# A change to a kernel

A Trainium2 kernel in raw Bass. Each change is traced through the code before it is run; then its result is given, and at the end why.

## The inputs

From the reference program:

~~~python
D_MODEL = 1024
BATCH = 1
SEQ = 2048
DEPTH = 1
N_GROUPS = 5
HEAD_DIM = 64
GROUP_HEADS = 4
GROUP_W = GROUP_HEADS * HEAD_DIM
MIX_W = N_GROUPS * GROUP_W
N_MEM = 256
CHUNK = 128
CONV_K = 4
RWKV_DECAY_RANK = 16
RWKV_A_RANK = 16
EPS = 1e-6
A_COLS = (GROUP_W, GROUP_W, GROUP_W)
B_COLS = (GROUP_W, GROUP_W, GROUP_W, GROUP_HEADS, GROUP_W)
C_COLS = (2 * GROUP_W, GROUP_W, GROUP_HEADS, GROUP_HEADS, GROUP_W, GROUP_W)
D_COLS = (GROUP_W, RWKV_DECAY_RANK, GROUP_W, GROUP_W, RWKV_A_RANK, GROUP_W)
M_COLS = (GROUP_W, GROUP_W)
GROUP_COLS = (sum(A_COLS), sum(B_COLS), sum(C_COLS), sum(D_COLS), sum(M_COLS))
D_W = sum(D_COLS)
IN_COLS = sum(GROUP_COLS)
CHUNK_2 = 64
Q_BLOCK = 128
A_HEADS = 4
A_HEAD_DIM = 128
A_WIDTH = A_HEADS * A_HEAD_DIM
A_KV_RANK = 128
IDX_HEADS = 8
IDX_DIM = 64
TOPK_MAX = 256
B_HEADS = 4
B_KEY_DIM = 128
B_VAL_DIM = 128
B_WIDTH = B_HEADS * B_VAL_DIM
B_FORGET = B_HEADS * B_KEY_DIM
D_MIX = A_WIDTH + B_WIDTH
REL_BUCKETS = 32
LN_EPS = 1e-5
def setup_inputs(seed=0):
    out = dict(first_inputs(seed))
    for name, value in second_inputs(seed + 1).items():
        if name != "x":
            out[name + "_2"] = value
    return out
def setup_inputs(seed=0):
    import zlib
    import numpy as np
    out = dict(_drawn_inputs(seed))
    spreads = {}
    factors = {'sgu_norm_g': 8.0,
     'sgu_b': 3.395,
     'fox_q_g': 8.0,
     'fox_k_g': 7.457,
     'mlstm_conv_b': 8.0,
     'mlstm_i_b': 200.0,
     'rwkv_w2': 6.671,
     'rwkv_a0': 6.269,
     'rwkv_k_k': 8.0,
     'rwkv_k_a': 2.684,
     'mem_norm_g': 8.0,
     'mem_q_g': 8.0,
     'mem_k_g': 8.0,
     'w_uk_2': 3.327,
     'w_uv_2': 2.875,
     'kv_norm_g_2': 8.0,
     'rel_bias_2': 8.0,
     'lb_logits_2': 4.684,
     'hgrn_norm_g_2': 17.855,
     'ln_b_2': 2.87}
    for name, (base, spread) in spreads.items():
        noise = np.random.default_rng([zlib.crc32(name.encode()), seed]).standard_normal(out[name].shape)
        drawn = base * np.exp(spread * noise) if base else spread * noise
        out[name] = jnp.asarray(drawn.astype(out[name].dtype))
    for name, factor in factors.items():
        out[name] = (out[name] * factor).astype(out[name].dtype)
    return out
~~~

## The kernel

This version passes the check below. Parts that the changes do not touch are left out, as marked.

~~~python
from contextlib import ExitStack, contextmanager
import numpy as np
import concourse.bass as bass
from concourse import mybir
F32 = mybir.dt.float32
F32R = mybir.dt.float32r
U32 = mybir.dt.uint32
I32 = mybir.dt.int32
U16 = mybir.dt.uint16
LN_EXP, TANH_EXP = "natural_log_exp_and_others", "exp_and_others"
SILU_TANH = "silu_and_others"
BF16 = mybir.dt.bfloat16
# ... lines 13 to 15 left out
P = 128
SEQ = 2048
TILES = SEQ // P
D_MODEL = 1024
KD = D_MODEL // P
# ... lines 21 to 39 left out
COLS2 = 3784
IDX_HEADS = 8
# ... lines 42 to 45 left out
PAD = 4
GROUP = 512
LEVELS = 7
BUCKETS = 32
TAB = 2560
NEAR = 512
def shape_constants():
    p = np.arange(P)[:, None]
    f = np.arange(P)[None, :]
    cols = [p == f, p <= f, p < f, p > f]
    for l in range(LEVELS):
        half = 1 << l
# ... lines 58 to 77 left out
def bucket_table():
    rel = np.arange(TAB) - (SEQ - 1)
    nb, max_dist = BUCKETS // 2, 256
# ... lines 81 to 88 left out
class Turns:
    HALF = 76
    def __init__(self, nc):
        self.sets = [[nc.alloc_semaphore(f"turn{a}_{n}") for n in range(self.HALF)] for a in range(2)]
# ... lines 93 to 96 left out
def step(nc, names):
    turns, names = nc.turns, names.split()
    own, before = turns.sets[turns.now], turns.ranges[1 - turns.now]
# ... lines 100 to 103 left out
        def _(sp):
            sp.sem_clear(before)
        yield block, type("Signals", (), dict(zip(names, own)))
        @block.gpsimd
        def _(pool):
            pool.drain()
class Buffers:
    def __init__(self, nc, ctx, phase):
        self._nc, self._ctx, self._phase = nc, ctx, phase
    def sb(self, name, shape, dt=F32):
        t = self._ctx.enter_context(self._nc.sbuf_tensor(f"{self._phase}_{name}", shape, dt))
        return t
    def ps(self, name, shape):
        t = self._ctx.enter_context(self._nc.psum_tensor(f"{self._phase}_{name}", shape, F32))
        return t
def together(engine, name, branches):
    at = []
    for n, branch in enumerate(branches):
        if name in branch:
            steps = branch[name](engine)
            place = next(steps, None)
            if place is not None:
                at.append([place, n, steps])
    while at:
        first = min(at, key=lambda b: (b[0], b[1]))
        place = next(first[2], None)
# ... lines 130 to 141 left out
def load(nc, name, pairs):
    with step(nc, "arrived") as (block, s):
        arrived = s.arrived
        @block.sync
        def _(sp):
            for dst, src in pairs:
                sp.dma_start(dst, src, allow_slow_non_contiguous=True).then_inc(arrived, 16)
            sp.wait_ge(arrived, 16 * len(pairs))
class Split:
# ... lines 151 to 182 stand in the diff
                for slot in range(4):
# ... lines 184 to 192 stand in the diff
                        for k in range(KD):
                            if t == 0:
                                pe.wait_ge(s.w_lo, KD * g + k + 1)
                            pe.matmul(sums, hT.hi[:, k, tile], wt.hi[:, k, 0:width], start=(k == 0), stop=False)
                            pe.matmul(sums, hT.hi[:, k, tile], wt.lo[:, k, 0:width], start=False, stop=False)
                            mm = pe.matmul(sums, hT.lo[:, k, tile], wt.hi[:, k, 0:width], start=False,
                                           stop=(k == KD - 1))
# ... lines 200 to 205 stand in the diff
                    eng.wait_ge(stored[m % 4], 16 * (m // 4))
                copy(stage[:, m % 4, 0:width], acc[:, m % 4, 0:width]).then_inc(copied[m % 2], 1)
# ... lines 208 to 221 stand in the diff
                for g, (n0, width) in enumerate(groups):
                    for k in range(KD):
# ... lines 224 to 232 stand in the diff
    pass
def spans(*ranges):
    return [(n, min(512, b - n)) for a, b in ranges for n in range(a, b, 512)]
UNITS = 6
REST = [[(0, 512)], [(512, 512)], [(1024, 512)], [(D_0, 512)], [(D_0 + 512, 512)], [(1536, 260), (D_0 + 1024, 32)]]
REST_STAGES = TILES * len(REST) // UNITS
REST_WEIGHTS = {0: 1, 1: 1, 3: 2, 4: 2, 6: 3, 7: 3, 8: 4, 9: 4, 11: 5, 12: 5}
REST_SIGNALS = "gt_in0 gt_in1 gt_in2 gw_in gw_hi gw_lo g_product ga_copied gd_copied g_stored0 g_stored1 "
def rest_buffers(B, w, hT, proj, big):
    b = Named()
    b.w_v, b.hT_d, b.proj, b.big = w.rearrange("(k p) n -> p k n", p=P), hT, proj, big
    b.raw = B.sb("graw", [P, KD // 2, 512])
    b.wt = [Split(B, f"gw{n}", [P, KD, 512]) for n in range(2)]
    b.hT = Split(B, "ghT", [P, 3, KD, P])
    b.stage = B.sb("gstage", [P, 2, 512])
# ... lines 248 to 250 left out
    for a, half in enumerate((b.hT.hi, b.hT.lo)):
        sp.dma_start(half[:, u % 3].bitcast(F32), b.hT_d[t, a]).then_inc(arrived, 16)
def rest_raw(b, sp, arrived, g, half):
    for k in range(KD // 2):
        at = 0
        for c0, width in REST[g]:
            sp.dma_start(b.raw[:, k, at:at + width], b.w_v[:, half * (KD // 2) + k, c0:c0 + width]).then_inc(arrived, 16)
            at += width
def rest_round(act, pool, b, g, half, hi, lo, arrived):
    wt, width = b.wt[g % 2], sum(wd for _, wd in REST[g])
    k0 = half * (KD // 2)
    if act:
        act.wait_ge(arrived, 16 * (KD // 2) * len(REST[g]))
        for k in range(KD // 2):
            act.activation(wt.hi[:, k0 + k, 0:width], b.raw[:, k, 0:width], ACT.Copy).then_inc(hi, 1)
    if pool:
        for k in range(KD // 2):
            pool.wait_ge(hi, k + 1)
            pool.tensor_tensor(wt.lo[:, k0 + k, 0:width], b.raw[:, k, 0:width], wt.hi[:, k0 + k, 0:width].bitcast(F32),
                               ALU.subtract).then_inc(lo, 1)
def stages_setup(nc, mb, qb, b, w, proj):
    with step(nc, "arrived w_in0 w_in1 w_hi pool_lo dve_lo t_in cleared") as (block, s):
        KH, wt = KD // 2, b.wt[0]
        w_in = (s.w_in0, s.w_in1)
        def lo(eng, n, done):
            eng.wait_ge(s.w_hi, n + 1)
            eng.tensor_tensor(wt.lo[:, n], b.raw[:, n % KH], wt.hi[:, n].bitcast(F32), ALU.subtract).then_inc(done, 1)
# ... lines 278 to 291 left out
        def _(act):
            act.preload_act_table_set(LN_EXP)
            for n in range(KD):
                if n % KH == 0:
                    act.wait_ge(w_in[n // KH], 16 * KH)
                act.activation(wt.hi[:, n], b.raw[:, n % KH], ACT.Copy).then_inc(s.w_hi, 1)
        @block.vector
        def _(dve):
            dve.memset(mb.state[:], 0.0).then_inc(s.cleared, 1)
            dve.memset(mb.m_prev[:], 0.0).then_inc(s.cleared, 1)
            dve.memset(mb.vx[:, :, :, HD:], 1.0).then_inc(s.cleared, 1)
            for n in range(1, KD, 2):
                lo(dve, n, s.dve_lo)
            dve.wait_ge(s.cleared, 3)
            dve.wait_ge(s.dve_lo, KH)
        @block.gpsimd
        def _(pool):
            for n in range(0, KD, 2):
                lo(pool, n, s.pool_lo)
            pool.wait_ge(s.pool_lo, KH)
def rest_products(b, s, stage):
# ... lines 313 to 316 left out
    half = int(REST_WEIGHTS.get(stage - 1) == g_next)
    at = lambda j, part: 0.005 + 0.97 * (j + part) / UNITS
    stored = (s.g_stored0, s.g_stored1)
    gt_in = (s.gt_in0, s.gt_in1, s.gt_in2)
    def sync(sp):
# ... lines 322 to 325 left out
        for j in range(UNITS):
# ... lines 327 to 333 left out
            n0 = 0
# ... lines 335 to 345 left out
    def tensor(pe):
        for j, u in enumerate(units):
            g = u // TILES
            wt, sums = b.wt[g % 2], b.big[:, 6 + j % 2, 0:sum(wd for _, wd in REST[g])]
# ... lines 350 to 362 left out
        width = sum(wd for _, wd in REST[u // TILES])
# ... lines 364 to 389 left out
    c.ident, c.upto, c.before, c.after, c.ones = (t[:, k] for k in (IDENT, UPTO, BEFORE, AFTER, ONES))
    return c
def tokens(ap, i, n, c0, c1, pad=0):
# ... lines 393 to 410 left out
    b.tp = B.ps("gtp", [P, HEADS, P])
# ... lines 412 to 421 left out
def sgu(c, B, s, proj, mixed, i):
# ... lines 423 to 443 left out
    def vector(dve):
# ... lines 445 to 458 left out
        for h in range(HEADS):
            cols = slice(h * HD, (h + 1) * HD)
# ... lines 461 to 480 left out
def memory_buffers(B, kv):
    MT = N_MEM // P
# ... lines 483 to 494 left out
PLACES = [0, 512, 1024, 1288]
MT = N_MEM // P
def first_projection(nc, c, w, consts, proj, spilled, kv):
    NT = MT + TILES
    with ExitStack() as ctx:
        B = Buffers(nc, ctx, "fp")
        ws = Split(B, "ws", [P, KD, PLACES[3] + 512])
        raw = B.sb("raw", [P, 4, 512])
        hT = Split(B, "hT", [P, 3, KD, P])
        xt = B.sb("xt", [P, 3, D_MODEL])
# ... lines 505 to 508 left out
        stage = B.sb("stage", [P, 4, 512])
# ... lines 510 to 513 left out
        acc = B.ps("acc", [P, 4, 512])
        tp = B.ps("tp", [P, 2, KD // 2, P])
# ... lines 516 to 519 left out
        with step(nc, "const_in eps_set gains_in zeroed zero_out x_in0 x_in1 x_in2 rs normed turned copied rounded rest "
# ... lines 521 to 523 left out
            x_in, spilt = (s.x_in0, s.x_in1, s.x_in2), (s.spilt0, s.spilt1, s.spilt2)
            w_in, stored = (s.w_in0, s.w_in1, s.w_in2, s.w_in3), (s.stored0, s.stored1, s.stored2, s.stored3)
            w_lo, copied = (s.pool_lo, s.dve_lo), (s.act_copied, s.dve_copied)
# ... lines 527 to 531 left out
            def _(sp):
                def rows(j):
                    if j >= 3:
                        sp.wait_ge(s.turned, 2 * (j - 2))
                    src = w['mem'][j * P:(j + 1) * P, :] if j < MT else w['x'][(j - MT) * P:(j - MT + 1) * P, :]
                    sp.dma_start(xt[:, j % 3], src).then_inc(x_in[j % 3], 16)
                def weights(n):
                    _, src, c0, width, j = slices[n]
                    if n >= 4:
                        sp.wait_ge(w_lo[n % 2], (n - 4) // 2 + 1)
                    sp.dma_start(raw[:, n % 4, 0:width], src[j * P:(j + 1) * P, c0:c0 + width]).then_inc(w_in[n % 4], 16)
# ... lines 543 to 584 left out
            def _(act):
# ... lines 586 to 595 left out
                def slice_hi(n):
                    place, _, _, width, j = slices[n]
# ... lines 598 to 813 left out
def fox_rwkv_and_gating(nc, c, w, proj, mixed):
    A = HD + 1
    with ExitStack() as ctx:
        B = Buffers(nc, ctx, "fox")
# ... lines 818 to 826 left out
        with ExitStack() as early:
            E = Buffers(nc, early, "foxq")
# ... lines 829 to 832 left out
                def _(sp):
                    g = sgu_setup_loads(ub, sp, s.sgu_in, w)
                    for dst, src in ((gq[:, 0], w['fox_q_g']), (gq[:, 1], w['fox_k_g']), (bf[:], w['fox_f_b'])):
                        sp.dma_start(dst, row(src)).then_inc(s.gains_in, 16)
                    n = fox_prepare_loads(pb, sp, s.ahead_in, proj, 0) + sgu_loads(ub, sp, s.ahead_in, proj, 0)
                    sp.wait_ge(s.sgu_in, g)
                    sp.wait_ge(s.gains_in, 48)
                    sp.wait_ge(s.ahead_in, n)
                @block.tensor
                def _(pe):
                    pe.wait_ge(s.sgu_in, 48)
                    for h in range(HEADS):
                        t = pe.transpose(ub.tp[:, h], ub.wt[:, h], c.ident)
                    t.then_inc(s.turned, 1)
                @block.vector
                def _(dve):
                    dve.memset(carry[:], 0.0).then_inc(s.cleared, 1)
                    dve.wait_ge(s.gains_in, 48)
                    dve.tensor_scalar(gq[:, 0], gq[:, 0], HD ** -0.5, None, ALU.mult).then_inc(s.scaled, 1)
                    dve.wait_ge(s.turned, 1)
                    dve.tensor_tensor(ub.wT[:], ub.tp[:], spread(c.upto, 1, HEADS), ALU.mult).then_inc(s.masked, 1)
# ... lines 854 to 859 left out
                    def _(sp):
                        together(sp, "sync", branches)
                    @block.scalar
                    def _(act):
                        together(act, "scalar", branches)
                    @block.vector
                    def _(dve):
                        together(dve, "vector", branches)
                    @block.tensor
                    def _(pe):
                        together(pe, "tensor", branches)
# ... lines 871 to 901 left out
                def _(act):
                    together(act, "scalar", branches)
                @block.vector
                def _(dve):
                    together(dve, "vector", branches)
                @block.tensor
                def _(pe):
                    together(pe, "tensor", branches)
# ... lines 910 to 940 left out
        n, before = turns[key]
# ... lines 942 to 962 left out
    def keep(act, h):
        for p, (x, wd) in enumerate(PIECES):
            n = h * NP + p
            yield at_turn(h, p) + 0.3 * pitch
            act.wait_ge(s.f_turned, n + 1)
            if n >= 2:
                act.wait_ge(s.f_weighed, n - 1)
            act.activation(pT[:, n % 2, 0:wd // P],
                           big[:, turns["T", h, p][0], 0:wd].rearrange("p (b t) -> p b t", t=P), ACT.Copy)\
               .then_inc(s.f_kept, 1)
# ... lines 973 to 1018 left out
    def turn(pe, h, p):
        x, wd = PIECES[p]
        n = take(pe, "T", h, p)
        for t in range(wd // P):
            m = pe.transpose(big[:, n, t * P:(t + 1) * P], L[:, h % 2, x + t * P:x + (t + 1) * P], c.ident)
        m.then_inc(s.f_turned, 1)
# ... lines 1025 to 1044 left out
    b.tp = E.ps("tp", [P, 2, HEADS, P])
# ... lines 1046 to 1055 left out
    aug, sq, ss, cum, tot, tp, carry, qT, kT, gq, fb = (b.aug, b.sq, b.ss, b.cum, b.tot, b.tp, b.carry, b.qT, b.kT,
                                                        b.gq, b.fb)
# ... lines 1058 to 1078 left out
        x2 = x.rearrange("p u a h d -> p u (a h d)")
# ... lines 1080 to 1151 left out
    b.nb = B.sb("nb", [P, HEADS])
    b.M = B.sb("M", [HEADS, P])
    b.nM = B.sb("nM", [HEADS, P])
    b.rows = B.sb("rows", [HEADS, 3, P])
# ... lines 1156 to 1169 left out
    for dst, src in pairs:
# ... lines 1171 to 1180 left out
    nb, cw = b.nb, b.cw
# ... lines 1182 to 1271 left out
    M, nM, rows, tok, cd, E, kw, inter, num, sq, ss = (b.M, b.nM, b.rows, b.tok, b.cd, b.E, b.kw, b.inter, b.num,
                                                       b.sq, b.ss)
# ... lines 1274 to 1398 left out
def memory_chunk(c, b, s, proj, t0, parity, more):
    MT = N_MEM // P
# ... lines 1401 to 1403 left out
    place = lambda h: 2 * (h % 2) + h // 2
    tq = big[:, 5, 0:2 * P].rearrange("p (j t) -> p j t", j=2)
    sc = big[:, 4:6].rearrange("p b (j t) -> p (b j) t", j=2)
    tp = big[:, 4:6].rearrange("p b (j m t) -> p (b j) m t", j=2, m=MT)
# ... lines 1408 to 1486 left out
def memory_and_mlstm(nc, c, w, proj, mixed, hT, kv):
    with ExitStack() as ctx:
        B = Buffers(nc, ctx, "mm")
# ... lines 1490 to 1495 left out
        def store(sp, s, t0, parity):
            sp.dma_start(mixed[bass.ds(t0, P), 2 * GW:3 * GW], mb.h[:, parity].rearrange("p h d -> p (h d)"))\
              .then_inc(s.stored, 16)
            sp.dma_start(mixed[bass.ds(t0, P), 4 * GW:5 * GW], qb.qz[:, parity, 0:GW]).then_inc(s.stored, 16)
            sp.wait_ge(s.stored, 32)
        def stage(t):
            t0, parity, front, back, more, before = t * P, t % 2, t + 1 < TILES, t >= 0, t + 2 < TILES, t >= 1
            rest = t + 1 < REST_STAGES
# ... lines 1504 to 1515 left out
                def _(sp):
                    if before:
                        store(sp, s, t0 - P, 1 - parity)
                    together(sp, "sync", branches)
                @block.gpsimd
                def _(pool):
                    together(pool, "gpsimd", branches)
                @block.scalar
                def _(act):
                    together(act, "scalar", branches)
                @block.vector
                def _(dve):
                    together(dve, "vector", branches)
                @block.tensor
                def _(pe):
                    together(pe, "tensor", branches)
# ... lines 1532 to 1535 left out
            def _(sp):
                store(sp, s, SEQ - P, 1)
# ... lines 1538 to 1557 left out
        for dst, src in pairs:
# ... lines 1559 to 1577 left out
    b.kn = B.sb("kn", [P, GW])
# ... lines 1579 to 1595 left out
def rwkv_front(c, B, s, proj, i):
# ... lines 1597 to 1601 left out
    loT, wa, kk, kn, sq, ss, ex, X, Pm = B.loT, B.wa, B.kk, B.kn, B.sq, B.ss, B.ex, B.X, B.Pm
# ... lines 1603 to 1648 left out
    def vector(dve):
# ... lines 1650 to 1695 left out
        for h in range(HEADS):
            yield (26 + 2 * h) / N
            dve.wait_ge(s.grams, h + 1)
            ps = B.big[:, h % 2].rearrange("p (b a t) -> p b a t", b=2, a=2)
# ... lines 1700 to 1791 left out
def rwkv_back(c, B, s, i):
# ... lines 1793 to 1800 left out
    def scalar(act):
# ... lines 1802 to 1810 left out
        act.activation(y.rearrange("p (j r) d -> p j r d", j=2), pairs(both), ACT.Copy).then_inc(s.ry_kept, 1)
# ... lines 1812 to 1846 left out
    def tensor(pe):
        yield 1 / N
        pe.wait_ge(s.s0_done, 1)
        for j in range(2):
            cols = slice(j * HD, (j + 1) * HD)
# ... lines 1852 to 1865 left out
        for j in range(2):
            cols = slice(j * HD, (j + 1) * HD)
# ... lines 1868 to 1870 left out
            for r in range(2):
                h = 2 * j + r
                pe.matmul(both[:, r, cols], G[:, 0, h, 0], U[:, h], start=False, stop=False)
                m = pe.matmul(both[:, r, cols], G[:, 1, h, 0], v[:, h], start=False, stop=True)
        m.then_inc(s.ry_ps, 1)
        yield 18 / N
        pe.wait_ge(s.ry_kept, 1)
        for j in range(2):
            dst = both[:, 0, j * P:(j + 1) * P]
            pe.matmul(dst, tl[:, 2, j * P:(j + 1) * P],
                      U[:, 2 * j:2 * j + 2].rearrange("p h d -> p (h d)"), start=True, stop=False)
            m = pe.matmul(dst, tl[:, 3, j * P:(j + 1) * P], x[:, D_V + j * P:D_V + (j + 1) * P],
                          start=False, stop=True)
# ... lines 1884 to 1902 stand in the diff
        if ln:
            gb = B.sb("gb", [P, 2, D_MODEL])
# ... lines 1905 to 2052 stand in the diff
                    xu = xt.rearrange("p (n c) -> p n c", n=2)
                    if not ln:
                        dve.tensor_tensor(xu, xu, acc[:, u % 2], ALU.add)
                        dve.drain().then_inc(s.added, 1)
                        dve.drain().then_inc(s.summed, 1)
                        continue
                    for n in range(2):
                        dve.scalar_tensor_tensor(out=xu[:, n], in0=xu[:, n], scalar=ALPHA, in1=acc[:, u % 2, n],
                                                 op0=ALU.mult, op1=ALU.add)
                    dve.drain().then_inc(s.added, 1)
                    for n in range(2):
                        dve.bn_stats(st[:, n], xu[:, n])
                    dve.drain()
                    dve.bn_aggr(ag[:], st[:].rearrange("p a b -> p (a b)"))
                    dve.drain().then_inc(s.vars, 1)
                    dve.wait_ge(s.rs, u + 1)
                    dve.tensor_scalar(xt, xt, ag[:, 0:1], ag[:, 1:2], ALU.subtract, ALU.mult)
                    dve.drain()
                    if u == 0:
                        dve.wait_ge(s.par_in, 32)
# ... lines 2073 to 2087 stand in the diff
HGRN_SIGNALS = ("hx_in hf_ahead sigs h_tanhs h_silus f_done logf turned_hq hq_kept turned_hk hk_kept sums b_kept pairs own_set "
                "diffs h_exps tilde picked e_in e_out ee_done ke_t ktok_done ho_ps up_ps sqd rs hy_done ")
BIAS_SIGNALS = "bias_in flipped flip_kept "
def bias_load(bias, s, table):
    def sync(sp):
        yield 0.003
        sp.dma_start(bias[:], bass.AP(tensor=table.tensor, offset=SEQ - NEAR, ap=[[1, P], [TAB, HEADS], [1, NEAR]]))\
          .then_inc(s.bias_in, 16)
# ... lines 2096 to 2123 left out
def index_scores(c, b, s, proj, big, k):
    W = (k + 1) * P
    iq, iw, iqT, rel, score = b.iq[:, k % 2], b.iw[:, k % 2], b.iqT, b.rel, b.score[:, k % 3]
    PIECES = [(x, min(512, W - x)) for x in range(0, W, 512)]
    NP = len(PIECES)
    TURNS = [(2 * j + r, x, wd) for j in range(IDX_HEADS // 2) for x, wd in PIECES for r in range(2)]
    first = 0.06
    place = lambda n: first + (0.96 - first) * n / (IDX_HEADS * NP + 1)
# ... lines 2132 to 2137 left out
    def vector(dve):
# ... lines 2139 to 2146 left out
        for n, (h, x, wd) in enumerate(TURNS):
# ... lines 2148 to 2157 left out
            d.then_inc(s.summed, 1)
# ... lines 2159 to 2161 left out
    def scalar(act):
        yield 0.04
        act.wait_ge(s.iq_turned, 1)
        act.activation(iqT[:].rearrange("p a t -> p (a t)"), big[:, 0], ACT.Copy).then_inc(s.iq_kept, 1)
# ... lines 2166 to 2190 left out
    b.hi = B.sb("hi", [P, SEQ], U16)
    b.lo = B.sb("lo", [P, 2, SEQ], U16)
# ... lines 2193 to 2195 left out
    b.kept = B.sb("kept", [P, 2, 3])
    b.counts = B.sb("counts", [P, 16])
    b.sums = B.sb("sums", [P, 16])
# ... lines 2199 to 2204 left out
        def _(dve):
            dve.memset(b.at[:, 2:3], -32767.5).then_inc(s.start_set, 1)
SELECT_SIGNALS = "low_found "
def upper_half(c, b, s, k):
    W = (k + 1) * P
    score = b.score[:, k % 3, 0:W]
    hi, lo, counts = b.hi[:, 0:W], b.lo[:, k % 2, 0:W], b.counts
# ... lines 2212 to 2251 left out
def lower_half(c, b, s, k):
    W = (k + 1) * P
    score, sel = b.score[:, k % 3, 0:W], b.sel[:, k % 2, 0:W]
    lo, signs, eq = b.lo[:, k % 2, 0:W], b.signs[:, 0:W], b.eq[:, 0:W]
# ... lines 2256 to 2258 left out
    sums, at, way = b.sums, b.at, b.way
# ... lines 2260 to 2329 left out
def attend(c, b, s, proj, big, k):
    H, R = 4, P
    W = (k + 1) * P
# ... lines 2333 to 2337 left out
    NP = len(PIECES)
# ... lines 2339 to 2356 left out
        n, before = turns[key if len(key) > 1 else key[0]]
# ... lines 2358 to 2397 left out
    def keep(act, h):
        for p, (x, wd) in enumerate(PIECES):
            n = h * NP + p
            yield at_turn(h, p) + 0.4 * pitch
            act.wait_ge(s.turned, n + 1)
            if n >= 2:
                act.wait_ge(s.weighed, n - 1)
            act.activation(pT[:, n % 2, 0:wd // P],
                           big[:, bank("T", h, p), 0:wd].rearrange("p (b t) -> p b t", t=P), ACT.Copy)\
               .then_inc(s.kept, 1)
# ... lines 2408 to 2477 left out
    def turn(pe, h, p):
        x, wd = PIECES[p]
        n = take(pe, "T", h, p)
        for t in range(wd // P):
            m = pe.transpose(big[:, n, t * P:(t + 1) * P], b.L[:, h % 2, x + t * P:x + (t + 1) * P], c.ident)
        m.then_inc(s.turned, 1)
# ... lines 2484 to 2538 left out
        def _(act):
            act.wait_ge(s.diffd, 1)
            act.activation(lb[:], lb[:], ACT.Exp).then_inc(s.expd, 1)
# ... lines 2542 to 2557 left out
        half = 1 << l
# ... lines 2559 to 2733 left out
def second_mixers(nc, c, w, proj, mix, table, onehot):
    H, R, KEEP = 4, 128, float(TOPK)
    with ExitStack() as ctx:
        B = Buffers(nc, ctx, "ds")
# ... lines 2738 to 2744 left out
        with ExitStack() as early:
            E = Buffers(nc, early, "dp")
# ... lines 2747 to 2777 left out
                def _(act):
                    act.wait_ge(s.squares, 1)
                    rstd(act, c, ss[:], R).then_inc(s.rs, 1)
# ... lines 2781 to 2795 left out
                def _(sp):
                    sp.wait_ge(s.bias_kept, 1)
                    sp.dma_start(table, tb[:]).then_inc(s.table_out, 16)
                    sp.wait_ge(s.table_out, 16)
# ... lines 2800 to 2809 left out
            def _(sp):
                n = index_loads(ib, sp, s.arrived, proj, TILES - 1) + attend_loads(ab, sp, s.arrived, proj, TILES - 1)
                n += hgrn_loads(hb, sp, s.arrived, proj, 0)
                sp.wait_ge(s.arrived, n)
        order = list(range(TILES - 1, -1, -1))
        for k in range(TILES + 4):
# ... lines 2816 to 2824 left out
            with step(nc, names) as (block, s):
# ... lines 2826 to 2840 left out
                def _(sp):
                    stores = 0
                    if k >= 4:
                        t = order[k - 4]
                        sp.dma_start(mix[t * P:(t + 1) * P, 0:512], ab.q[:, t % 2]).then_inc(s.stored, 16)
                        stores += 1
                    if 1 <= k <= TILES:
                        t = k - 1
                        sp.dma_start(mix[t * P:(t + 1) * P, 512:1024], hb.y[:, t % 2].rearrange("p h d -> p (h d)"))\
                          .then_inc(s.stored, 16)
                        stores += 1
                    if stores:
                        sp.wait_ge(s.stored, 16 * stores)
                    together(sp, "sync", branches)
                @block.gpsimd
                def _(pool):
                    together(pool, "gpsimd", branches)
                @block.scalar
                def _(act):
                    together(act, "scalar", branches)
                @block.vector
                def _(dve):
                    together(dve, "vector", branches)
                @block.tensor
                def _(pe):
                    together(pe, "tensor", branches)
def program(nc, t, consts, onehot, out):
    w = {n: (v[0] if v.shape[0] == 1 else v) for n, v in t.items()}
    out = out[0]
    def scratch(name, shape):
        return nc.dram_tensor(name, shape, F32, kind="Internal").ap()
    proj1, mixed1 = scratch("proj1", [SEQ + PAD, COLS1]), scratch("mixed1", [SEQ, MIX1])
    x2 = scratch("x2", [SEQ, D_MODEL])
    proj2, mixed2 = scratch("proj2", [SEQ, COLS2]), scratch("mixed2", [SEQ, D_MODEL])
    table = scratch("table", [HEADS, TAB])
    turned = nc.dram_tensor("turned", [TILES, 2, P, KD, P], F32, kind="Internal").ap()
    nc.turns = Turns(nc)
    with ExitStack() as ctx:
        c = constant_buffers(nc, ctx)
        with ExitStack() as own:
            kv = memory_values(Buffers(nc, own, "kv"))
            first_projection(nc, c, w, consts, proj1, turned, kv)
# ... lines 2883 to 2891 stand in the diff
INPUTS = """x mem norm_g w_in w_out sgu_norm_g sgu_w sgu_b fox_q_g fox_k_g fox_f_b mlstm_conv_w mlstm_conv_b
mlstm_i_b mlstm_f_b mlstm_out_g rwkv_mu rwkv_w0 rwkv_w2 rwkv_a0 rwkv_a2 rwkv_k_k rwkv_k_a rwkv_r_k rwkv_ln_g
mem_norm_g mem_w_kv mem_q_g mem_k_g w_in_2 w_uk_2 w_uv_2 kv_norm_g_2 rel_bias_2 lb_logits_2 hgrn_norm_g_2 w_o_2
ln_g_2 ln_b_2""".split()
def kernel(**inputs):
    import concourse.bacc as bacc
    from concourse.bass_utils import run_bass_kernel_spmd
    nc = bacc.Bacc("TRN2", target_bir_lowering=False, num_devices=1)
# ... lines 2900 to 2912 left out
~~~

## The check

Each version is built for the chip and then run in the instruction-level simulator with its race detector on. The run must end, and the outputs must be finite and agree with the reference within bounds. A version can fail by a data race, a semaphore race, a deadlock, NaN or inf, wrong values, a read of memory that it has not written, or a refusal by the build. The simulator fills memory that was never written with NaN and refuses most reads of bytes that still belong to an earlier tile.

## Change 1, to the kernel above

~~~diff
--- before.py
+++ after.py
@@ -151,32 +151,43 @@
     def __init__(self, B, name, shape):
         self.hi = B.sb(f"{name}_hi", shape, F32R)
         self.lo = B.sb(f"{name}_lo", shape, F32R)
-def gemm(nc, c, hT, w, out, groups, name, pad):
+def second_projection(nc, c, x, w, out, groups, raw):
     w_v = w.rearrange("(k p) n -> p k n", p=P)
     with ExitStack() as ctx:
-        B = Buffers(nc, ctx, name)
-        raw = B.sb("w", [P, KD, 512])
+        B = Buffers(nc, ctx, "g2")
+        hT = Split(B, "hT", [P, KD, SEQ])
+        xt = B.sb("xt", [P, 3, D_MODEL // 2])
+        tp = B.ps("tp", [P, 2, KD // 2, P])
         wt = Split(B, "ws", [P, KD, 512])
         stage = B.sb("stage", [P, 4, 512])
         acc = B.ps("acc", [P, 4, 512])
-        with step(nc, "w_in w_hi w_lo w_free product act_copied dve_copied stored0 stored1 stored2 stored3") \
+        with step(nc, "w_in w_hi w_lo w_free product act_copied dve_copied stored0 stored1 stored2 stored3 "
+                      "x_in0 x_in1 x_in2 turned x_hi x_lo") \
                 as (block, s):
             stored = (s.stored0, s.stored1, s.stored2, s.stored3)
-            copied = (s.act_copied, s.dve_copied)
+            copied, x_in = (s.act_copied, s.dve_copied), (s.x_in0, s.x_in1, s.x_in2)
             @block.sync
             def _(sp):
                 def weights(g):
                     n0, width = groups[g]
                     for k in range(KD):
-                        if g:
-                            sp.wait_ge(s.w_lo, KD * (g - 1) + k + 1)
+                        sp.wait_ge(s.w_lo, KD * (g - 1) + k + 1)
                         sp.dma_start(raw[:, k, 0:width], w_v[:, k, n0:n0 + width]).then_inc(s.w_in, 16)
-                weights(0)
+                def half_rows(v):
+                    t, c0 = v // 2, v % 2 * 512
+                    if v >= 3:
+                        sp.wait_ge(s.turned, v - 2)
+                    sp.dma_start(xt[:, v % 3], x[t * P:(t + 1) * P, c0:c0 + 512]).then_inc(x_in[v % 3], 16)
+                for v in range(5):
+                    half_rows(v)
                 for g, (n0, width) in enumerate(groups):
                     for t in range(TILES):
                         m = g * TILES + t
+                        if g == 0:
+                            for v in range(2 * t + 7 if t else 5, min(2 * t + 9, 2 * TILES)):
+                                half_rows(v)
                         sp.wait_ge(copied[m % 2], m // 2 + 1)
-                        sp.dma_start(out[pad + t * P:pad + (t + 1) * P, n0:n0 + width], stage[:, m % 4, 0:width])\
+                        sp.dma_start(out[t * P:(t + 1) * P, n0:n0 + width], stage[:, m % 4, 0:width])\
                           .then_inc(stored[m % 4], 16)
                         if t == 1 and g + 1 < len(groups):
                             weights(g + 1)
@@ -184,9 +195,23 @@
                     sp.wait_ge(stored[slot], 16 * TILES * len(groups) // 4)
             @block.tensor
             def _(pe):
+                def turn(t):
+                    for half in range(2):
+                        v = 2 * t + half
+                        pe.wait_ge(x_in[v % 3], 16 * (v // 3 + 1))
+                        if t:
+                            pe.wait_ge(s.x_lo, 2 * (t - 1) + half + 1)
+                        for k in range(4):
+                            m = pe.transpose(tp[:, half, k], xt[:, v % 3, k * P:(k + 1) * P], c.ident)
+                        m.then_inc(s.turned, 1)
+                turn(0)
                 for g, (n0, width) in enumerate(groups):
                     for t in range(TILES):
                         m = g * TILES + t
+                        if g == 0 and t + 1 < TILES:
+                            turn(t + 1)
+                        if g == 0:
+                            pe.wait_ge(s.x_lo, 2 * (t + 1))
                         if m >= 4:
                             pe.wait_ge(copied[m % 2], (m - 4) // 2 + 1)
                         tile, sums = slice(t * P, (t + 1) * P), acc[:, m % 4, 0:width]
@@ -200,6 +225,17 @@
                             if t == TILES - 1 and k < KD - 1:
                                 mm.then_inc(s.w_free, 1)
                         mm.then_inc(s.product, 1)
+            def tile_hi(act, t):
+                for half in range(2):
+                    act.wait_ge(s.turned, 2 * t + half + 1)
+                    act.activation(hT.hi[:, 4 * half:4 * half + 4, t * P:(t + 1) * P], tp[:, half], ACT.Copy)\
+                       .then_inc(s.x_hi, 1)
+            def tile_lo(dve, t):
+                for half in range(2):
+                    place = (slice(None), slice(4 * half, 4 * half + 4), slice(t * P, (t + 1) * P))
+                    dve.wait_ge(s.x_hi, 2 * t + half + 1)
+                    dve.tensor_tensor(hT.lo[place], tp[:, half], hT.hi[place].bitcast(F32), ALU.subtract)\
+                       .then_inc(s.x_lo, 1)
             def copy_out(eng, copy, m, width):
                 eng.wait_ge(s.product, m + 1)
                 if m >= 4:
@@ -208,14 +244,19 @@
             @block.scalar
             def _(act):
                 for g, (n0, width) in enumerate(groups):
-                    act.wait_ge(s.w_in, 16 * KD * (g + 1))
+                    if g:
+                        act.wait_ge(s.w_in, 16 * KD * g)
                     for k in range(KD):
                         if g and k < KD - 1:
                             act.wait_ge(s.w_free, (KD - 1) * (g - 1) + k + 1)
                         elif g:
                             act.wait_ge(s.product, TILES * g)
                         act.activation(wt.hi[:, k, 0:width], raw[:, k, 0:width], ACT.Copy).then_inc(s.w_hi, 1)
+                        if g == 0 and k in (4, 7):
+                            tile_hi(act, (k - 4) // 3)
                     for t in range(0, TILES, 2):
+                        for u in (t + 2, t + 3) if g == 0 and t + 3 < TILES else ():
+                            tile_hi(act, u)
                         copy_out(act, lambda o, i: act.activation(o, i, ACT.Copy), g * TILES + t, width)
             @block.vector
             def _(dve):
@@ -224,9 +265,16 @@
                         dve.wait_ge(s.w_hi, KD * g + k + 1)
                         dve.tensor_tensor(wt.lo[:, k, 0:width], raw[:, k, 0:width],
                                           wt.hi[:, k, 0:width].bitcast(F32), ALU.subtract).then_inc(s.w_lo, 1)
+                        if g == 0 and k in (4, 7):
+                            tile_lo(dve, (k - 4) // 3)
+                    if g == 0:
+                        tile_lo(dve, 2)
                     if g:
                         copy_out(dve, dve.tensor_copy, g * TILES - 1, groups[g - 1][1])
                     for t in range(1, TILES - 1, 2):
+                        for u in (t + 2, t + 3) if g == 0 else ():
+                            if u < TILES:
+                                tile_lo(dve, u)
                         copy_out(dve, dve.tensor_copy, g * TILES + t, width)
                 copy_out(dve, dve.tensor_copy, TILES * len(groups) - 1, groups[-1][1])
 class Named:
@@ -1884,19 +1932,18 @@
         m.then_inc(s.st_ps, 1)
     return {"scalar": scalar, "vector": vector, "tensor": tensor}
 ALPHA = 2.0 ** 0.25
-def project_out(nc, c, mix, w_out, x_old, x_out, name, turned_out=None, ln=None):
+def project_out(nc, c, mix, w_out, x_old, x_out, name, ln=None, ahead=()):
     K = mix.shape[1] // P
     KB = [(k, min(4, K - k)) for k in range(0, K, 4)]
     nb = len(KB)
+    def passed(u, b):
+        return 2 * b + u + 1 if u < 2 else (nb - 1) * u + b + 1
     with ExitStack() as ctx:
         B = Buffers(nc, ctx, name)
-        wo = B.sb("wo", [P, K if not ln else 2, D_MODEL])
-        if ln:
-            ws = Split(B, "ws", [P, K, D_MODEL])
-            mS = Split(B, "mS", [P, K, P])
-        m = B.sb("m", [P, K * P])
         x = B.sb("x", [P, 3, D_MODEL])
-        mT = mS.hi if ln else B.sb("mT", [P, K, P])
+        ws = Split(B, "ws", [P, K, D_MODEL])
+        mS = Split(B, "mS", [P, 2, K, P])
+        m = B.sb("m", [P, 2, K * P])
         tp = B.ps("tp", [P, nb, 4, P])
         acc = B.ps("acc", [P, 2, 2, 512])
         loads = []
@@ -1905,148 +1952,131 @@
             st = B.sb("st", [P, 2, 6])
             ag = B.sb("ag", [P, 2])
             loads += [(gb[:, 0], row(ln[0])), (gb[:, 1], row(ln[1]))]
-        else:
-            tq = B.ps("tq", [P, 4, P])
-        with step(nc, "w_in0 w_in1 w_in2 par_in m_in x_in0 x_in1 x_in2 turned kept passed prod added summed vars rs "
-                      "stored0 stored1 stored2 x_turned x_hi x_lo w_hi w_lo kept_lo wa_in wb_in") as (block, s):
+        with step(nc, "w_in0 w_in1 w_in2 w_hi w_lo par_in ahead_in m_in0 m_in1 x_in0 x_in1 x_in2 turned kept kept_lo "
+                      "passed prod added summed vars rs stored0 stored1 stored2") as (block, s):
             x_in, stored = (s.x_in0, s.x_in1, s.x_in2), (s.stored0, s.stored1, s.stored2)
-            w_in = (s.w_in0, s.w_in1, s.w_in2)
-            w_v = w_out.rearrange("(k p) n -> p k n", p=P)
+            w_in, m_in = (s.w_in0, s.w_in1, s.w_in2), (s.m_in0, s.m_in1)
             @block.sync
             def _(sp):
+                def columns(u):
+                    if u >= 2:
+                        sp.wait_ge(s.turned, nb * (u - 1))
+                    sp.dma_start(m[:, u % 2], mix[u * P:(u + 1) * P, :]).then_inc(m_in[u % 2], 16)
+                def rows(u):
+                    if u >= 3:
+                        sp.wait_ge(stored[u % 3], 16 * (u // 3))
+                    sp.dma_start(x[:, u % 3], x_old[u * P:(u + 1) * P, :]).then_inc(x_in[u % 3], 16)
                 def store(u):
                     sp.wait_ge(s.summed, u + 1)
                     sp.dma_start(x_out[u * P:(u + 1) * P, :], x[:, u % 3]).then_inc(stored[u % 3], 16)
+                columns(0)
+                for k in range(K):
+                    if k >= 3:
+                        sp.wait_ge(s.w_lo, k - 2)
+                    sp.dma_start(x[:, k % 3], w_out[k * P:(k + 1) * P, :]).then_inc(w_in[k % 3], 16)
+                    if k == 0:
+                        columns(1)
+                sp.wait_ge(s.w_lo, K)
+                rows(0)
+                rows(1)
+                columns(2)
+                rows(2)
+                for dst, src in loads:
+                    sp.dma_start(dst, src).then_inc(s.par_in, 16)
                 for u in range(TILES):
-                    if u:
-                        sp.wait_ge(s.turned, nb * u)
-                    sp.dma_start(m[:], mix[u * P:(u + 1) * P, :]).then_inc(s.m_in, 16)
-                    if u == 0:
-                        for k in range(0 if ln else K):
-                            sp.dma_start(wo[:, k], w_v[:, k]).then_inc(w_in[k // 4], 16)
-                        for k in range(K if ln else 0):
-                            if k >= 2:
-                                sp.wait_ge(s.w_lo, k - 1)
-                            sp.dma_start(wo[:, k % 2], w_v[:, k]).then_inc((s.wa_in, s.wb_in)[k % 2], 16)
-                    if u >= 3:
-                        store(u - 3)
-                        sp.wait_ge(stored[u % 3], 16 * (u // 3))
-                        if not ln:
-                            sp.wait_ge(s.x_turned, 2 * (u - 2))
-                    sp.dma_start(x[:, u % 3], x_old[u * P:(u + 1) * P, :]).then_inc(x_in[u % 3], 16)
-                    if u == 1:
-                        for dst, src in loads:
-                            sp.dma_start(dst, src).then_inc(s.par_in, 16)
-                for u in range(TILES - 3, TILES):
+                    if u + 3 < TILES:
+                        columns(u + 3)
                     store(u)
+                    if u + 3 < TILES:
+                        rows(u + 3)
+                    if u == 4:
+                        for dst, src in ahead:
+                            sp.dma_start(dst, src).then_inc(s.ahead_in, 16)
                 for slot in range(3):
                     sp.wait_ge(stored[slot], 16 * len(range(slot, TILES, 3)))
+                if ahead:
+                    sp.wait_ge(s.ahead_in, 16 * len(ahead))
             @block.tensor
             def _(pe):
                 def turn(u):
-                    pe.wait_ge(s.m_in, 16 * (u + 1))
+                    pe.wait_ge(m_in[u % 2], 16 * (u // 2 + 1))
                     for b, (k0, kn) in enumerate(KB):
                         if u:
-                            pe.wait_ge(s.kept_lo if ln else s.kept, nb * (u - 1) + b + 1)
+                            pe.wait_ge(s.kept_lo, nb * (u - 1) + b + 1)
                         for k in range(kn):
-                            t = pe.transpose(tp[:, b, k], m[:, (k0 + k) * P:(k0 + k + 1) * P], c.ident)
+                            t = pe.transpose(tp[:, b, k], m[:, u % 2, (k0 + k) * P:(k0 + k + 1) * P], c.ident)
                         t.then_inc(s.turned, 1)
-                def multiply(u, b):
-                    k0, kn = KB[b]
-                    pe.wait_ge(s.kept_lo if ln else s.kept, nb * u + b + 1)
-                    if u == 0 and not ln:
-                        pe.wait_ge(w_in[b], 16 * kn)
-                    if u >= 2 and b == 0:
-                        pe.wait_ge(s.added, u - 1)
+                def products(u, k):
+                    for n in range(2):
+                        cols, sums = slice(n * 512, (n + 1) * 512), acc[:, u % 2, n]
+                        pe.matmul(sums, mS.hi[:, u % 2, k], ws.hi[:, k, cols], start=(k == 0), stop=False)
+                        pe.matmul(sums, mS.hi[:, u % 2, k], ws.lo[:, k, cols], start=False, stop=False)
+                        t = pe.matmul(sums, mS.lo[:, u % 2, k], ws.hi[:, k, cols], start=False, stop=(k == K - 1))
+                    return t
+                turn(0)
+                turn(1)
+                for b, (k0, kn) in enumerate(KB):
+                    if b == nb - 1:
+                        turn(2)
+                    pe.wait_ge(s.kept_lo, nb + b + 1)
                     for k in range(k0, k0 + kn):
-                        if ln and u == 0:
-                            pe.wait_ge(s.w_lo, k + 1)
-                        for n in range(2 if ln else 0):
-                            cols, sums = slice(n * 512, (n + 1) * 512), acc[:, u % 2, n]
-                            pe.matmul(sums, mS.hi[:, k], ws.hi[:, k, cols], start=(k == 0), stop=False)
-                            pe.matmul(sums, mS.hi[:, k], ws.lo[:, k, cols], start=False, stop=False)
-                            t = pe.matmul(sums, mS.lo[:, k], ws.hi[:, k, cols], start=False, stop=(k == K - 1))
-                        for n in range(0 if ln else 2):
-                            t = pe.matmul(acc[:, u % 2, n], mT[:, k], wo[:, k, n * 512:(n + 1) * 512],
-                                          start=(k == 0), stop=(k == K - 1))
-                    t.then_inc(s.passed if b < nb - 1 else s.prod, 1)
-                def turn_x(u, half):
-                    pe.wait_ge(s.summed, u + 1)
-                    if 2 * u + half:
-                        pe.wait_ge(s.x_lo, 2 * u + half)
-                    for k in range(4):
-                        t = pe.transpose(tq[:, k], x[:, u % 3, (4 * half + k) * P:(4 * half + k + 1) * P], c.ident)
-                    t.then_inc(s.x_turned, 1)
-                turn(0)
-                for u in range(TILES):
+                        pe.wait_ge(s.w_lo, k + 1)
+                        for u in range(2):
+                            t = products(u, k)
+                            if k == k0 + kn - 1:
+                                t.then_inc(s.passed if b < nb - 1 else s.prod, 1)
+                for u in range(2, TILES):
                     if u + 1 < TILES:
                         turn(u + 1)
-                    for b in range(nb):
-                        multiply(u, b)
-                        if not ln and u and b < 2:
-                            turn_x(u - 1, b)
-                if not ln:
-                    turn_x(TILES - 1, 0)
-                    turn_x(TILES - 1, 1)
+                    pe.wait_ge(s.added, u - 1)
+                    for b, (k0, kn) in enumerate(KB):
+                        pe.wait_ge(s.kept_lo, nb * u + b + 1)
+                        for k in range(k0, k0 + kn):
+                            t = products(u, k)
+                        t.then_inc(s.passed if b < nb - 1 else s.prod, 1)
             @block.scalar
             def _(act):
-                def keep(u, b):
-                    act.wait_ge(s.turned, nb * u + b + 1)
-                    if u and b < nb - 1:
-                        act.wait_ge(s.passed, (nb - 1) * (u - 1) + b + 1)
-                    elif u:
-                        act.wait_ge(s.prod, u)
-                    k0, kn = KB[b]
-                    act.activation(mT[:, k0:k0 + kn], tp[:, b, 0:kn], ACT.Copy).then_inc(s.kept, 1)
-                def round_x(u, half):
-                    act.wait_ge(s.x_turned, 2 * u + half + 1)
-                    act.activation(turned_out.hi[:, 4 * half:4 * half + 4, u * P:(u + 1) * P], tq[:], ACT.Copy)\
-                       .then_inc(s.x_hi, 1)
+                def keep(u):
+                    for b, (k0, kn) in enumerate(KB):
+                        act.wait_ge(s.turned, nb * u + b + 1)
+                        if u >= 2 and b < nb - 1:
+                            act.wait_ge(s.passed, passed(u - 2, b))
+                        elif u >= 2:
+                            act.wait_ge(s.prod, u - 1)
+                        act.activation(mS.hi[:, u % 2, k0:k0 + kn], tp[:, b, 0:kn], ACT.Copy).then_inc(s.kept, 1)
                 if ln:
                     act.preload_act_table_set(LN_EXP)
-                for b in range(nb):
-                    keep(0, b)
-                for k in range(K if ln else 0):
-                    act.wait_ge((s.wa_in, s.wb_in)[k % 2], 16 * (k // 2 + 1))
-                    act.activation(ws.hi[:, k], wo[:, k % 2], ACT.Copy).then_inc(s.w_hi, 1)
+                keep(0)
+                for k in range(K):
+                    act.wait_ge(w_in[k % 3], 16 * (k // 3 + 1))
+                    act.activation(ws.hi[:, k], x[:, k % 3], ACT.Copy).then_inc(s.w_hi, 1)
+                    if k == 0:
+                        keep(1)
                 for u in range(TILES):
-                    for b in range(nb):
-                        if u + 1 < TILES:
-                            keep(u + 1, b)
-                        if not ln and u and b < 2:
-                            round_x(u - 1, b)
+                    if u + 2 < TILES:
+                        keep(u + 2)
                     if ln:
                         act.wait_ge(s.vars, u + 1)
                         act.activation(ag[:, 1:2], ag[:, 1:2], ACT.Ln, bias=c.eps[:, 1:2])
                         act.drain()
                         act.activation(ag[:, 1:2], ag[:, 1:2], ACT.Exp, scale=-0.5).then_inc(s.rs, 1)
-                if not ln:
-                    round_x(TILES - 1, 0)
-                    round_x(TILES - 1, 1)
             @block.vector
             def _(dve):
-                def rest_x(u):
-                    for half in range(2):
-                        place = (slice(None), slice(4 * half, 4 * half + 4), slice(u * P, (u + 1) * P))
-                        dve.wait_ge(s.x_hi, 2 * u + half + 1)
-                        dve.tensor_tensor(turned_out.lo[place], tq[:], turned_out.hi[place].bitcast(F32),
-                                          ALU.subtract).then_inc(s.x_lo, 1)
-                def rest_m(u, b):
-                    dve.wait_ge(s.kept, nb * u + b + 1)
-                    if u and b < nb - 1:
-                        dve.wait_ge(s.passed, (nb - 1) * (u - 1) + b + 1)
-                    elif u:
-                        dve.wait_ge(s.prod, u)
-                    k0, kn = KB[b]
-                    dve.tensor_tensor(mS.lo[:, k0:k0 + kn], tp[:, b, 0:kn], mS.hi[:, k0:k0 + kn].bitcast(F32),
-                                      ALU.subtract).then_inc(s.kept_lo, 1)
-                for b in range(nb if ln else 0):
-                    rest_m(0, b)
+                def rest(u):
+                    for b, (k0, kn) in enumerate(KB):
+                        dve.wait_ge(s.kept, nb * u + b + 1)
+                        dve.tensor_tensor(mS.lo[:, u % 2, k0:k0 + kn], tp[:, b, 0:kn],
+                                          mS.hi[:, u % 2, k0:k0 + kn].bitcast(F32), ALU.subtract).then_inc(s.kept_lo, 1)
+                rest(0)
+                for k in range(K):
+                    dve.wait_ge(s.w_hi, k + 1)
+                    dve.tensor_tensor(ws.lo[:, k], x[:, k % 3], ws.hi[:, k].bitcast(F32), ALU.subtract)\
+                       .then_inc(s.w_lo, 1)
+                    if k == 0:
+                        rest(1)
                 for u in range(TILES):
-                    for b in range(nb if ln and u + 1 < TILES else 0):
-                        rest_m(u + 1, b)
-                    if not ln and u:
-                        rest_x(u - 1)
+                    if u + 2 < TILES:
+                        rest(u + 2)
                     dve.wait_ge(x_in[u % 3], 16 * (u // 3 + 1))
                     dve.wait_ge(s.prod, u + 1)
                     xt = x[:, u % 3]
@@ -2073,15 +2103,6 @@
                     dve.tensor_tensor(xt, xt, gb[:, 0], ALU.mult)
                     dve.drain()
                     dve.tensor_tensor(xt, xt, gb[:, 1], ALU.add).then_inc(s.summed, 1)
-                if not ln:
-                    rest_x(TILES - 1)
-            if ln:
-                @block.gpsimd
-                def _(pool):
-                    for k in range(K):
-                        pool.wait_ge(s.w_hi, k + 1)
-                        pool.tensor_tensor(ws.lo[:, k], wo[:, k % 2], ws.hi[:, k].bitcast(F32), ALU.subtract)\
-                            .then_inc(s.w_lo, 1)
 INDEX_SIGNALS = "iq_ahead iq_scaled iq_turned iq_kept dots relus summed "
 ATTEND_SIGNALS = ("q_ahead g_in silus q_turned q_kept ql_ps ql_kept biased logits added maxed exps turned kept weighed "
                   "o_kept o_ps y_done ")
@@ -2883,9 +2904,10 @@
             memory_and_mlstm(nc, c, w, proj1, mixed1, turned, kv)
         fox_rwkv_and_gating(nc, c, w, proj1, mixed1)
         with ExitStack() as own:
-            hT = Split(Buffers(nc, own, "second"), "hT", [P, KD, SEQ])
-            project_out(nc, c, mixed1, w['w_out'], w['x'], x2, "po", turned_out=hT)
-            gemm(nc, c, hT, w['w_in_2'], proj2, spans((0, COLS2)), "g2", 0)
+            raw, w_v = Buffers(nc, own, "second").sb("raw", [P, KD, 512]), w['w_in_2'].rearrange("(k p) n -> p k n", p=P)
+            project_out(nc, c, mixed1, w['w_out'], w['x'], x2, "po",
+                        ahead=[(raw[:, k], w_v[:, k, 0:512]) for k in range(KD)])
+            second_projection(nc, c, x2, w['w_in_2'], proj2, spans((0, COLS2)), raw)
         second_mixers(nc, c, w, proj2, mixed2, table, onehot)
         project_out(nc, c, mixed2, w['w_o_2'], x2, out, "pf", ln=(w['ln_g_2'], w['ln_b_2']))
     nc.sync.sem_clear(nc.turns.ranges[1 - nc.turns.now])
~~~

### Trace

1. The hunks in order.
- `gemm` becomes `second_projection`. `raw` is passed in; the function owns `hT`, `xt` (3 slots), `tp` (2 banks) and semaphores `x_in0..2 turned x_hi x_lo`. The sync queue gains `half_rows` and loses `weights(0)`.
- PE gains `turn(t)`; ACT and DVE gain `tile_hi` and `tile_lo`.
- `project_out` loses `wo`, `mT`, `tq` and the turned output. It gains split weights on both calls, two-slot `mS` and `m`, weights staged in `x`, `ahead`, and tiles 0 and 1 multiplied together. The gpsimd block goes.
- `program` allocates `raw` first, passes `ahead`, then calls `second_projection` on `x2`.

2. Space.
Old peak per partition in the first call: hT 131072, wo 40960, m 5120, x 12288, mT 5120 = 194560 bytes.
New `second_projection`: raw 16384, hT 131072, xt 6144, ws 32768, stage 8192 = 194560 bytes, exactly the old peak. The constants are added to both.
New first `project_out` (K = 10): raw 16384, x 12288, ws 81920, mS 20480, m 10240 = 141312. With `ln` (K = 8) it is about 108 KiB.
PSUM: nb = 3 gives 3 + 4 = 7 banks; the second projection takes 2 + 4. The 23 or fewer signals stay under `HALF = 76`. Space closes.

3. Weight staging in `project_out`.
DMA k goes to `x[:, k % 3]` after `w_lo >= k - 2`, so k = 3 waits for DVE's subtraction of k = 0, which itself followed `w_hi` 1. Slot sharing is safe, and one `w_in` semaphore never has two DMAs in flight. ACT waits 16*(k//3+1): k = 9 needs 64 on `w_in0`, from loads 0, 3, 6, 9.
Does w_lo depend on products? ACT runs keep(0), k = 0, keep(1); DVE runs rest(0), k = 0, rest(1). turn(1) needs `kept_lo` 1..3 from rest(0), and `columns(1)` is issued right after load 0. No product is involved, so `w_lo` reaches 10. Then `rows(0)` may overwrite slot 0: `sp.wait_ge(s.w_lo, K)` closes it.

4. First block on PE, nb = 3.
turn(2) precedes b = 2 and needs `m_in0 >= 32` (columns(2)), issued after `w_lo >= 10` and `turned >= 3`. It also needs `kept_lo` 4..6 from rest(1). All are reachable.
`passed` counts: b = 0 gives 1, 2; b = 1 gives 3, 4. The helper gives passed(0,b) = 1, 3 and passed(1,b) = 2, 4. Tile 2 gives 5, 6 and 2*2+b+1 = 5, 6. With nb = 2: 1, 2, then 3 = 1*2+0+1. These match.
Interleaved groups for tiles 0 and 1 use acc banks 0-1 and 2-3. By the Trainium skill's PSUM page, `first_mm` clears only its own bank's bits, so the two open groups do not disturb each other. The transposes use other banks.

5. Reuse of `mS`.
keep(2) chunk b overwrites slot 0 after passed 1, 3, and the last chunk after `prod >= 1`. Those increments sit on the last of the hi and lo products of that chunk, and the TensorE page says matmuls complete in program order. rest(2) has no `passed` wait of its own, but its `kept` wait follows ACT's, so the lo half is ordered too.

6. Steady loop, `project_out`.
PE u = 2: turn(3) needs columns(3), issued at sync u = 0 after `turned >= 6`, and rest(2), whose last chunk needs only prod 1. Then `added >= 1`, which DVE gives after prod 1.
Middle, turn(8) at PE u = 7: columns(8) is issued at sync u = 5, after store(4) and rows(7). store(4) needs summed 5, thus prod 5, already past. rows(7) waits `stored[1] >= 32`, met by store(4).
Last: columns(15), store(12), rows(15) at u = 12; PE u = 15 has no turn and waits added 14. ACT's loop stops keep at tile 15, DVE's likewise. Final stored waits are 96, 80, 80, matching 6, 5, 5 tiles.

7. PSUM conflicts there. turn(u) into bank b waits for `kept_lo` of the previous tile, which follows both ACT's and DVE's reads. DVE reads acc slot u%2 after prod u+1 while PE writes the other slot; PE returns only after `added`, sent from a DVE drain. No bank meets two engines.

8. `ln` path: x slots hold rows only after the weights are consumed. `par_in` totals 32. The `ag` exchange with ACT still goes vars, rs; ACT's keep(u+2) precedes vars u+1 and DVE's rest(u+2) precedes its statistics, so neither waits in a circle.

9. `raw` for group 0: who writes it? Eight DMAs in `ahead` at u == 4, then `sp.wait_ge(s.ahead_in, 16 * len(ahead))` = 128 before the step ends. Columns 0:512 equal the first span. In the next function ACT drops the g = 0 wait and for g uses 16*KD*g; weights(1) contributes 128. weights(g) waits `w_lo` KD*(g-1)+k+1, so refilling raw follows both readers. `x2` is complete in DRAM by the stored waits. The step's inner barrier lines are left out, but work is handed from step to step by them throughout.

10. `half_rows`: initial 0..4, t = 0 gives 5..8, t = 1 gives 9, 10, t = 12 gives 31. All 32 are covered once. Slot v waits turned v-2, the completion of half v-3; PE waited for that half's full 16, so `x_in` has one DMA at a time.

11. Does the second projection's start lock?
v = 8 waits turned 6, meaning turn(2), which is in PE trip 1 after product 0. turn(1) needs x_lo 2 (DVE after k = 4); turn(2) needs x_lo 4 (after k = 7). ACT's tile_hi(0), tile_hi(1) stand at the same places. Product 0 needs only w_lo 8 and x_lo 2. No store is needed.
ACT t = 0: tile_hi(2), tile_hi(3). turn(3) needs x_lo 6, from `tile_lo(dve, 2)` before the DVE copy loop, and v = 7 is already issued. DVE t = 1: tile_lo(3), tile_lo(4), then copy 1. tile_hi(4) follows ACT's copy 0; v = 9 follows store 0. It closes.

12. Middle, ACT t = 6: tile_hi(8), tile_hi(9), copy 6. turn(9) needs products through 7 (copy 3 done), x_lo of tile 8 (DVE t = 5), and v = 19, sent at sync t = 6 after store 5. Copy 5 follows tile_lo(8), whose tile_hi(8) needs v = 17, sent at sync t = 5 after store 4. No cycle. Last: ACT t = 12 takes 14, 15; DVE t = 13 takes 15 and skips 16. All tiles are rounded once.

13. Layout and operands: half v's transpose k lands in `tp[:, half, k]` and goes to `hT[:, 4*half+k, tile]`, matching the contraction row. Each tp half is 512 fp32, one bank. DVE takes one PSUM input only. GpSimd is no longer used, and it never touched PSUM.

14. Numerics: w_out products change from fp32 to the hi/lo scheme of three products, dropping only lo*lo. Small differences may reach the top-k selection, a residual risk rather than a visible error.

15. No fault survives. The riskiest access is the reuse of x slots for rows after weights, closed by `sp.wait_ge(s.w_lo, K)`; next is the tightly staggered tile order on ACT, DVE and sync, which traces without a cycle. The forecast is a pass.

Verdict before the run: it passes the check (chance of passing: 88 in 100).

### Result

The version passed the check. It also gave the right result on a Trainium2 chip.

## Why change 1 passed

A near version deadlocked:

~~~text
DeadlockException: Deadlock detected!
simulate(): machine quiescent with 28 timeline(s) still parked — deadlock:
  core 0 I-23287: parked on SemWait { wait: SyncWait { sync_type: semaphore, id: 105, ant_name: Some("turn0_5"), wait_mode: sem_ge_imm, wait_value: Some(1), wait_reg: None }, receive_overhead_ns: 0 }
  core 0 I-23809: parked on SemWait { wait: SyncWait { sync_type: semaphore, id: 112, ant_name: Some("turn0_12"), wait_mode: sem_ge_imm, wait_value: Some(48), wait_reg: None }, receive_overhead_ns: 12 }
[cut]
~~~

From that version to this one:

~~~diff
--- before.py
+++ after.py
@@ -185,5 +185,5 @@
                         m = g * TILES + t
                         if g == 0:
-                            for v in range(2 * t + 5, min(2 * t + 7, 2 * TILES)):
+                            for v in range(2 * t + 7 if t else 5, min(2 * t + 9, 2 * TILES)):
                                 half_rows(v)
                         sp.wait_ge(copied[m % 2], m // 2 + 1)
~~~

The tightest place is the sync queue in `second_projection`. At t = 0 ACT runs `tile_hi(act, 2)` and `tile_hi(act, 3)` before it copies product 0. `tile_hi(act, 3)` waits for `turned` 7 and 8, so half 7 must be loaded and transposed first. Sync, however, stops at `sp.wait_ge(copied[m % 2], m // 2 + 1)` for that same copy. `range(2 * t + 7 if t else 5, min(2 * t + 9, 2 * TILES))` sends halves 5 to 8 ahead of that wait. Later trips keep the lead: t = 1 sends 9 and 10, and `tile_hi(act, 4)` comes after copy 0.

The near version's range sent only 5 and 6 at t = 0; half 7 came at t = 1, behind the wait. Counted in the printed signal list, `turn0_5` is `act_copied` with value 1, which is sync's wait for copy 0. `turn0_12` is `x_in1` with value 48, which fits only v = 7, since 16 * (7 // 3 + 1) = 48. PE waited for half 7, ACT likely for `turned` 8 (its line is cut), and sync for ACT.

The rule comes from the code: each queue meets its own waits in order, so a load must precede any wait that depends on it. The message shows two of the three waits in the cycle, those of sync and PE; ACT's follows from the code.

The trace in hindsight. The forecast was right. Step 11 decided it: `tile_hi(3)` precedes copy 0 and "v = 7 is already issued", with step 10's count 5..8 behind it and step 12 carrying the lead to the middle and the end. Step 2 is false in "The 23 or fewer signals": `project_out` names 24, still under 76. Step 15 put the x slot reuse first, while the near version broke in the staggered order that it put second. Step 9 rested on left-out barrier lines between steps. Step 14's doubt about top-k selection is settled for this test's inputs by the simulator pass and the right result on the chip.

To carry over. When loads are interleaved with stores on one in-order queue, check for the first trip that every load which the copying engine needs before its copy is issued before the queue's wait for that copy.
